# A change to a kernel

A Trainium2 kernel in raw Bass. Each change is traced through the code before it is run; then its result is given, and at the end why.

## The inputs

From the reference program:

~~~python
D_MODEL = 1024
BATCH = 1
SEQ = 512
DEPTH = 1
MEM_LEN = 256
HEAD_DIM = 64
EPS = 1e-6
A_HEADS = 6
A_PATTERNS = ((128, 1), (512, 4), (2048, 16))
N_BUCKETS = 32
REL_MAX_DIST = 2048
B_HEADS = 4
B_KEY_DIM = 64
B_VAL_DIM = 96
B_CHUNK = 64
C_HEADS = 4
N_EXPERTS = 64
TOP_K = 8
N_GROUPS = 8
TOPK_GROUPS = 4
EXPERT_HIDDEN = 256
SHARED_HIDDEN = 256
ROUTED_SCALE = 2.5
MOE_BLOCK = 128
A_WIDTH = A_HEADS * HEAD_DIM
B_QK_WIDTH = B_HEADS * B_KEY_DIM
B_WIDTH = B_HEADS * B_VAL_DIM
C_WIDTH = C_HEADS * HEAD_DIM
N_BRANCHES = 3
IN_SPLITS = (A_WIDTH, A_WIDTH, A_WIDTH, B_QK_WIDTH, B_QK_WIDTH, B_WIDTH, B_WIDTH, C_WIDTH, N_BRANCHES * D_MODEL)
IN_WIDTH = sum(IN_SPLITS)
kernel_name = 'hybrid_dilated_hgrn2_memxattn_moe_block'
_drawn_inputs = setup_inputs
def setup_inputs(seed: int = 0) -> dict:
    key = jax.random.key(seed)
    ks = jax.random.split(key, 24)
    f32 = jnp.float32
    def nrm(k, shape, scale):
        return jax.random.normal(k, shape, f32) * scale
    def gain(k, shape):
        return 1.0 + 0.02 * jax.random.normal(k, shape, f32)
    L = DEPTH
    return {
        'x': nrm(ks[0], (BATCH, SEQ, D_MODEL), 1.0),
        'mem': nrm(ks[1], (BATCH, MEM_LEN, D_MODEL), 1.0),
        'attn_norm_g': gain(ks[2], (L, D_MODEL)),
        'w_in': nrm(ks[3], (L, D_MODEL, IN_WIDTH), D_MODEL ** -0.5),
        'q_norm_a': gain(ks[4], (L, HEAD_DIM)),
        'k_norm_a': gain(ks[5], (L, HEAD_DIM)),
        'rel_bias': nrm(ks[6], (N_BUCKETS, A_HEADS), 0.1),
        'lb_logits': nrm(ks[7], (DEPTH + 1, B_QK_WIDTH), 0.5),
        'out_norm_b': gain(ks[8], (L, B_WIDTH)),
        'mem_norm_g': gain(ks[9], (L, D_MODEL)),
        'w_mem_kv': nrm(ks[10], (L, D_MODEL, 2 * C_WIDTH), D_MODEL ** -0.5),
        'q_norm_c': gain(ks[11], (L, HEAD_DIM)),
        'k_norm_c': gain(ks[12], (L, HEAD_DIM)),
        'w_branch_a': nrm(ks[13], (L, A_WIDTH, D_MODEL), A_WIDTH ** -0.5),
        'w_branch_b': nrm(ks[14], (L, B_WIDTH, D_MODEL), B_WIDTH ** -0.5),
        'w_branch_c': nrm(ks[15], (L, C_WIDTH, D_MODEL), C_WIDTH ** -0.5),
        'w_out': nrm(ks[16], (L, D_MODEL, D_MODEL), D_MODEL ** -0.5),
        'ffn_norm_g': gain(ks[17], (L, D_MODEL)),
        'w_router': nrm(ks[18], (L, D_MODEL, N_EXPERTS), D_MODEL ** -0.5),
        'router_bias': nrm(ks[19], (L, N_EXPERTS), 0.01),
        'w_exp_up': nrm(ks[20], (L, N_EXPERTS, D_MODEL, 2 * EXPERT_HIDDEN), D_MODEL ** -0.5),
        'w_exp_down': nrm(ks[21], (L, N_EXPERTS, EXPERT_HIDDEN, D_MODEL), EXPERT_HIDDEN ** -0.5),
        'w_shared_up': nrm(ks[22], (L, D_MODEL, 2 * SHARED_HIDDEN), D_MODEL ** -0.5),
        'w_shared_down': nrm(ks[23], (L, SHARED_HIDDEN, D_MODEL), SHARED_HIDDEN ** -0.5),
    }
def setup_inputs(seed=0):
    import zlib
    import numpy as np
    out = dict(_drawn_inputs(seed))
    spreads = {}
    factors = {'q_norm_a': 3.409, 'mem_norm_g': 2.954, 'q_norm_c': 3.559}
    for name, (base, spread) in spreads.items():
        noise = np.random.default_rng([zlib.crc32(name.encode()), seed]).standard_normal(out[name].shape)
        drawn = base * np.exp(spread * noise) if base else spread * noise
        out[name] = __import__('jax').numpy.asarray(drawn.astype(out[name].dtype))
    for name, factor in factors.items():
        out[name] = (out[name] * factor).astype(out[name].dtype)
    return out
~~~

## The kernel

This version passes the check below. Parts that the changes do not touch are left out, as marked.

~~~python
from contextlib import ExitStack
import numpy as np
import concourse.bass as bass
from concourse import mybir
F32 = mybir.dt.float32
F32R = mybir.dt.float32r
I32 = mybir.dt.int32
U32 = mybir.dt.uint32
ALU = mybir.AluOpType
ACT = mybir.ActivationFunctionType
AX = mybir.AxisListType
P = 128
D, T, M = 1024, 512, 256
KD, NT, NM = D // P, T // P, M // P
HD = 64
AW, BK, BV, CW = 6 * HD, 4 * HD, 4 * 96, 4 * HD
VD = 96
EPS = 1e-6
LEVELS = 7
E, FH = 64, 256
# ... lines 21 to 23 left out
SPAN = T + P
QA, KA, VA, QB, IB, OG, QC, GATES = 0, 384, 768, 1152, 1664, 2048, 2432, 2688
A_PAIRS, C_PAIRS = 3, 2
# ... lines 27 to 38 stand in the diff
    level = np.where(c >= r, np.bitwise_xor(r, c), 1000)
    square = np.stack([r == c, r + c == P - 1, np.broadcast_to(c, (P, P)), r < c, np.ones((P, P)), level], 1)
    d = T - 1 - np.arange(SPAN)
    times = ((d >= 0) & (d <= 128)).astype(int) + ((d >= 0) & (d % 4 == 0)) + ((d >= 0) & (d % 16 == 0))
    far = 16 + (np.log(np.maximum(d, 1).astype(np.float32) / np.float32(16)) / np.float32(np.log(128.0))
                * np.float32(16)).astype(np.int32)
# ... lines 45 to 52 stand in the diff
    }
def ahead(n, last):
    return min(max(BLOCKS * (TURN - n) - LEAD, 0), BLOCKS) if last else BLOCKS
def view(a, *shape):
    names = "abcd"[:len(shape)]
    return a if len(shape) == 1 else a.rearrange(
        f"p ({' '.join(names)}) -> p {' '.join(names)}", **dict(zip(names[1:], shape[1:])))
def bcast(a, *shape):
    return a.broadcast_to(list(shape))
def build(nc, io, out, const, u_dram, table_dram, debug=None):
    ctx = ExitStack()
    with ctx:
        def sem(name):
# ... lines 66 to 70 left out
        def at(offset, *shape):
            return view(arena[:, offset:offset + int(np.prod(shape))], *shape)
        def take(*shape):
            offset = top[0]
            top[0] += int(np.prod(shape))
            assert top[0] <= words, top[0]
# ... lines 77 to 82 stand in the diff
        x_at = take(NT, D)
        x_tok = at(x_at, NT, D)
        hT_at = take(KD, T)
        bias_at = take(6, T)
        bias = at(bias_at, 6, T)
        ring_at = take(3, KD, T)
        gates_at = take(3 * KD, T)
# ... lines 90 to 94 left out
        ib_at, og_at = take(NT, BV), take(NT, BV)
        ib, og = at(ib_at, NT, BV), at(og_at, NT, BV)
        qc = at(take(NT, CW), NT, CW)
        staging_at = take(2, NT, P)
# ... lines 99 to 101 left out
        logits_at = take(2, T)
# ... lines 103 to 127 left out
        ro = [at(ib_at + n * 256, NT, E) for n in range(16)]
        (score, choice, masked, masked2, picked, weight, place) = ro[0:7]
        router_bias = at(ib_at + 11 * 256, E)
        rs = at(ib_at + 11 * 256 + E, 1024)
        def rounded(name, offset, *shape):
            n = int(np.prod(shape))
            tensor = nc.alloc_sbuf_tensor_at(name, [P, n], F32R, offset=arena_base + 4 * offset)
            return view(tensor[:, 0:n], *shape)
# ... lines 136 to 145 left out
        s_down_w = at(logits_at, 2, D)
        front_raw = [arena[:, ring_at + 2048 * n:ring_at + 2048 * (n + 1)] for n in range(2)]
# ... lines 148 to 168 stand in the diff
        eps = small[:, 298:299]
        ps = [ctx.enter_context(nc.psum_tensor(f"bank{n}", [P, 512], F32)) for n in range(8)]
        c_in = [sem(f"const_in{n}") for n in range(12)]
        x_in = [sem(f"x_in{t}") for t in range(NT)]
        mem_in = sem("mem_in")
        front_in = [sem(f"front_in{s}") for s in range(2)]
        front_high, front_low, front_used = map(sem, ("front_high", "front_low", "front_used"))
        f_done, f_high, f_low, gains_done, gains_out = map(sem, ("f_done", "f_high", "f_low", "gains_done", "gains_out"))
# ... lines 177 to 179 left out
        v_step = sem("v_step")
# ... lines 181 to 188 left out
        qk_done, max_ready, exp_done, pT_done, pT_out, pv_done, y_done = map(
            sem, ("qk_done", "max_ready", "exp_done", "pT_done", "pT_out", "pv_done", "y_done"))
        gate_done, gate_tanh, gate_out = map(sem, ("gate_done", "gate_tanh", "gate_out"))
        x_again, s_down_in = sem("x_again"), sem("s_down_in")
        yT_done, yT_high, yT_low, mix_done, mix_taken, mixed, mixT_high, mixT_low = map(
            sem, ("yT_done", "yT_high", "yT_low", "mix_done", "mix_taken", "mixed", "mixT_high", "mixT_low"))
        x1_done, x1_ready, x1_squared, x1_rooted, u_ready = map(sem, ("x1_done", "x1_ready", "x1_squared", "x1_rooted", "u_ready"))
        u_stored, uT_done, uT_high, uT_low, router_high, router_low = map(
            sem, ("u_stored", "uT_done", "uT_high", "uT_low", "router_high", "router_low"))
        r_done, r_tanh, r_turned, picked_ready, place_done, routed = map(sem, ("r_done", "r_tanh", "r_turned", "picked_ready", "place_done", "routed"))
        s_up, s_tanhed, s_hidden, s_hidT_done, s_hidT_out, s_down, out_ready, out_stored = map(
# ... lines 200 to 211 stand in the diff
        def block_shape(w):
            if w < G0:
# ... lines 214 to 228 left out
        for kind, k in plan:
            if kind == "group":
                units += [(groups[k][0], t) for t in range(tiles_of.get(groups[k][0], NT))]
            elif kind not in ("level", "increments"):
                units.append((kind, k))
        number = {u: n for n, u in enumerate(units)}
# ... lines 235 to 240 stand in the diff
            if w < G0:
                return (unit_done, group_done(w // 2)) if w % 2 else (front_used, w // 2 + 1)
# ... lines 243 to 249 left out
        def _(sp):
            for t in range(NT):
                sp.dma_start(x_tok[:, t, :], io["x"][0, t * P:(t + 1) * P, :]).then_inc(x_in[t], 16)
            for name, r0 in (("attn_norm_g", 0), ("mem_norm_g", 8), ("lb_logits", 20)):
                src = io[name].rearrange("a (k p) -> (a k) p", p=P)
# ... lines 255 to 286 left out
            for h in range(6):
                src = bass.AP(table_dram.tensor, h * SPAN, [[1, P], [1, T]])
# ... lines 289 to 292 left out
            with sp.Fori(0, (B0 - G0) // 2 - 1) as i:
                for q in range(2):
                    sp.wait_ge(front_low, i * 2 + (G0 + q + 1))
                    src = w_in[:, :, bass.ds(i * 512 + (GATES + 256 * (q + 2)), 256)]
                    sp.dma_start(raw_block(G0 + q), src).then_inc(front_in[q], 16)
# ... lines 298 to 300 left out
            sp.wait_ge(max_ready, A_PAIRS * UNITS)
            sp.dma_start(ffn_gain, bcast(io["ffn_norm_g"], P, D)).then_inc(c_in[11], 16)
# ... lines 303 to 309 stand in the diff
                sp.wait_ge(u_ready, t + 1)
                sp.dma_start(u_dram[t * P:(t + 1) * P, :], u_tok[:, t, :]).then_inc(u_stored, 16)
            sp.wait_ge(x1_done, 2 * NT)
# ... lines 313 to 351 left out
        def _(pool):
            pool.memset(eps, EPS).then_inc(c_in[8], 1)
            pool.wait_ge(c_in[8], 1)
            pool.memset(rel[32:33, :], 1.0).then_inc(c_in[8], 1)
            for n, name in enumerate(("q_norm_a", "k_norm_a", "q_norm_c", "k_norm_c")):
                for half in range(2):
                    pool.dma_start(gain_rows[16 + n:17 + n, half * HD:(half + 1) * HD], io[name]).then_inc(c_in[1], 16)
# ... lines 359 to 419 stand in the diff
                return nc.scalar.activation(o, i, ACT.Copy, **kw)
            def high_block(w):
                if w >= S0:
                    act.wait_ge(*((mixed, KD) if w == S0 else (x1_done, 2 * NT)))
# ... lines 424 to 433 left out
            nc.scalar.activation(small[:, 6:10], small[:, 0:4], ACT.Sqrt, bias=eps,
                                 scale=1.0 / D).then_inc(x_rooted, 1)
# ... lines 436 to 585 left out
            for t in range(NT):
# ... lines 587 to 590 left out
                nc.scalar.activation(small[:, 6 + t:7 + t], small[:, t:t + 1], ACT.Sqrt, bias=eps,
                                     scale=1.0 / D).then_inc(x1_rooted, 1)
# ... lines 593 to 599 left out
            nc.scalar.activation(r_sig[0:E, :], ps[4][0:E, :], ACT.Tanh, scale=0.5).then_inc(r_tanh, 1)
            for t in range(NT):
                act.wait_ge(s_up, t + 1)
                nc.scalar.activation(s_hid[:, t, :], ps[t][:, 0:FH], ACT.Tanh, scale=0.5).then_inc(s_tanhed, 1)
            def shared():
                for t in range(NT):
                    act.wait_ge(s_hidT_done, t + 1)
# ... lines 607 to 621 stand in the diff
                act.wait_ge(gT_done, m + 1)
                for half in range(2):
                    copy(gatheredT[:, n % 2, 0, 4 * half:4 * half + 4, :],
                         view(ps[half][:, 0:4 * ROWS], 4, ROWS)).then_inc(gT_high, 1)
            def gate_tanh_of(n, m, used):
                act.wait_ge(block_used, used)
                nc.scalar.activation(e_tanh[0:ROWS, n % 2, :], ps[2 + 3 * (n % 2)][0:ROWS, 0:FH], ACT.Tanh,
                                     scale=0.5).then_inc(tanh_done, 1)
# ... lines 630 to 635 left out
            def expert(n, m, u, round0, start=False, last=False):
                q, blocks = BLOCKS * n + LEAD, ahead(n, last)
                act.wait_ge(hidT_done, m + 1)
                copy(hidT[:, n % 2, 0, :], ps[3][:, 0:2 * ROWS]).then_inc(hidT_high, 1)
                if not start:
                    result(n + 1, m - 1, u + 2)
                for j in range(min(blocks, 2)):
                    high(q + j, u + (LEAD + j), round0)
                if not last or n + 1 < TURN:
                    gate_tanh_of(n + 1, m + 1, u + 4)
                if not last or n + 2 < TURN:
# ... lines 647 to 657 stand in the diff
                high(3, u0 + 3, rounds)
                gate_tanh_of(0, m0, u0 + 2)
                high_tokens(1, m0 + 1)
                high(4, u0 + 4, rounds)
                for n in range(TURN):
                    expert(n, m0 + n, u0 + BLOCKS * n, rounds, start=n == 0)
                with act.Fori(1, E // TURN - 1) as g:
                    for n in range(TURN):
                        expert(n, m0 + (g * TURN + n), u0 + (g * (BLOCKS * TURN) + BLOCKS * n), rounds + g * 2)
                last = E - TURN
                for n in range(TURN):
                    expert(n, m0 + (last + n), u0 + BLOCKS * (last + n), rounds + last // 2, last=True)
                result(TURN - 1, m0 + (E - 1), u0 + BLOCKS * E)
            expert_pass(0, 0, 0, shared)
            fullest = act.value_load(most_i[0:1, 0:1], min_val=0, max_val=T)
# ... lines 673 to 679 stand in the diff
            steps = [0]
            def then(ins):
                steps[0] += 1
                ins.then_inc(v_step, 1)
                dve.wait_ge(v_step, steps[0])
# ... lines 685 to 867 left out
                def then(ins):
                    k[0] += 1
                    ins.then_inc(v_step, 1)
                    dve.wait_ge(v_step, base + k[0])
# ... lines 872 to 965 left out
            def shared_hidden(t):
                dve.wait_ge(s_tanhed, t + 1)
                then(v.scalar_tensor_tensor(s_hid[:, t, :], s_hid[:, t, :], 1.0, ps[t][:, 0:FH], ALU.add, ALU.mult))
                v.scalar_tensor_tensor(s_hid[:, t, :], s_hid[:, t, :], 0.5, ps[t][:, FH:2 * FH], ALU.mult,
                                       ALU.mult).then_inc(s_hidden, 1)
            def shared():
                def take_down(t):
                    for half in range(2):
                        dve.wait_ge(s_down, 2 * t + half + 1)
                        x_v = x_tok[:, t, half * 512:(half + 1) * 512]
                        ins = v.tensor_tensor(x_v, x_v, ps[(2 * t + half) % 4][:, :], ALU.add)
                        if half:
# ... lines 978 to 991 stand in the diff
            best = view(rs[:, 0:256], NT * GROUPS, 8)
            for n in range(NT * GROUPS):
# ... lines 994 to 1026 left out
            v.tensor_scalar(picked, masked2, 2 * MASKED, None, ALU.is_lt).then_inc(picked_ready, 1)
            dve.wait_ge(picked_ready, 1)
            then(v.tensor_tensor(weight, score, picked, ALU.mult))
# ... lines 1030 to 1048 stand in the diff
                v.tensor_tensor(both[:, 1], raw[q % RAW], both[:, 0].bitcast(F32), ALU.subtract).then_inc(low_done, 1)
            def low_tokens(n, m):
                for half in range(2):
                    dve.wait_ge(gT_high, m * 2 + half + 1)
# ... lines 1053 to 1081 stand in the diff
                q, blocks = BLOCKS * n + LEAD, ahead(n, last)
                dve.wait_ge(hidT_high, m + 1)
                parts = hidT[:, n % 2, :, :]
# ... lines 1085 to 1124 stand in the diff
                    expert(n, m0 + n, n, u0 + BLOCKS * n)
                with dve.Fori(1, E // TURN - 1) as g:
                    for n in range(TURN):
                        expert(n, m0 + (g * TURN + n), g * TURN + n, u0 + (g * (BLOCKS * TURN) + BLOCKS * n))
# ... lines 1129 to 1142 stand in the diff
            tr = nc.tensor.transpose
            def products(bank, left, right, first, last):
                for q, (a, b) in enumerate(((0, 0), (1, 0), (0, 1))):
                    ins = mm(bank, left[a], right[b], start=first and q == 0, stop=last and q == 2)
                return ins
            def feature_major(f):
                if f >= 4:
                    pe.wait_ge(f_low, f - 3)
                src, tiles, k = (xn, NT, f) if f < KD else (mem, NM, f - KD)
# ... lines 1152 to 1154 left out
            def group(g, n):
                name, _, width = groups[g]
# ... lines 1157 to 1401 left out
            def shared():
                def turn_hidden(t):
                    pe.wait_ge(s_hidden, t + 1)
                    if t == 0:
                        pe.wait_ge(routed, 1)
                    elif t >= 2:
                        pe.wait_ge(s_hidT_out, t - 1)
                    for f in range(2):
                        last = tr(ps[6 - t % 2][:, f * P:(f + 1) * P], s_hid[:, t, f * P:(f + 1) * P], ident)
# ... lines 1411 to 1437 stand in the diff
                    last = tr(ps[k // 4][:, (k % 4) * ROWS:(k % 4 + 1) * ROWS], gathered[0:ROWS, n % 2, k * P:(k + 1) * P],
                              ident[0:ROWS, 0:ROWS])
                last.then_inc(gT_done, 1)
            def up(n, m, u):
                pe.wait_ge(gT_low, m * 2 + 2)
                for j in range(2):
                    pe.wait_ge(low_done, u + (j + 1))
                    both = split[(BLOCKS * n + j) % SPLIT]
                    for kk in range(4):
                        k = 4 * j + kk
# ... lines 1448 to 1460 stand in the diff
                    transpose_tokens(n + 2, m + 2, turn + (n + 2) // 2)
                pe.wait_ge(low_done, u + 3)
                pe.wait_ge(hidT_low, m + 1)
                if not isinstance(m, int) or m >= 1:
                    pe.wait_ge(y_ready, m)
                both = split[(BLOCKS * n + 2) % SPLIT]
                for half in range(2):
                    for f in range(2):
# ... lines 1469 to 1499 stand in the diff
def kernel(**inputs):
    import concourse.bacc as _bacc
    from concourse.bass_utils import run_bass_kernel_spmd as _run
    nc = _bacc.Bacc("TRN2", target_bir_lowering=False, num_devices=1)
    arrays, io, const = {}, {}, {}
    inputs["w_branches"] = np.concatenate([np.asarray(inputs[f"w_branch_{n}"])[0] for n in "abc"], 0)
    for name in _INS:
        a = np.ascontiguousarray(inputs[name])
        arrays[f"in_{name}_dram"] = a
        io[name] = nc.dram_tensor(f"in_{name}_dram", a.shape, mybir.dt.from_np(a.dtype), kind="ExternalInput").ap()
    for name, a in shape_constants().items():
        arrays[f"const_{name}_dram"] = a
        const[name] = nc.dram_tensor(f"const_{name}_dram", a.shape, mybir.dt.from_np(a.dtype), kind="ExternalInput").ap()
    out = nc.dram_tensor("out_0_dram", (1, T, D), F32, kind="ExternalOutput").ap()
    u_dram = nc.dram_tensor("u_rows", (T, D), F32).ap()
    table_dram = nc.dram_tensor("distance_table", (6, SPAN), F32).ap()
# ... lines 1516 to 1518 left out
~~~

## The check

Each version is built for the chip and then run in the instruction-level simulator with its race detector on. The run must end, and the outputs must be finite and agree with the reference within bounds. A version can fail by a data race, a semaphore race, a deadlock, NaN or inf, wrong values, a read of memory that it has not written, or a refusal by the build. The simulator fills memory that was never written with NaN and refuses most reads of bytes that still belong to an earlier tile.

## Change 1, to the kernel above

~~~diff
--- before.py
+++ after.py
@@ -27,12 +27,17 @@
 UNITS = 2 * NT
 EARLY = 3 * KD - (A_PAIRS + C_PAIRS) * UNITS // 2
 ROWS = 96
+DMA_ENGINES = 16
+SHARE = ROWS // DMA_ENGINES
 PASSES = -(-T // ROWS)
 TURN = 4
 BLOCKS = 3
 RAW, SPLIT = 6, 6
 LEAD = 5
 NO_TOKEN = 4096.0
+PER = P // DMA_ENGINES
+SETS = E // PER
+TO_INT = 12582912.0
 def shape_constants():
     i = np.arange(P)
     r, c = i[:, None], i[None, :]
@@ -45,8 +50,14 @@
     bucket = np.where(d < 16, d, np.minimum(far, 31))
     hot = (bucket[None, :] == np.arange(32)[:, None]) & (times > 0)[None, :]
     last = np.where(times > 0, np.log(np.maximum(times, 1)), MASKED)
-    tokens = np.stack([i + P * t - NO_TOKEN for t in range(NT)], 1)
+    tokens = np.stack([i + P * t - NO_TOKEN for t in range(NT) for _ in range(SETS)], 1)
+    engine, turn, share = np.arange(DMA_ENGINES), np.arange(TURN), np.arange(SHARE)
+    dealt_to = (engine[None, :] - turn[:, None] * (DMA_ENGINES // TURN)) % DMA_ENGINES
+    own = i[:, None] // DMA_ENGINES == np.arange(P // DMA_ENGINES)[None, :]
+    fold = np.arange(ROWS)[None, None, :] == (i[:, None] % DMA_ENGINES * SHARE + share[None, :])[:, :, None]
+    deal = np.concatenate([fold.reshape(P, SHARE * ROWS), np.broadcast_to(dealt_to.reshape(1, -1), (P, TURN * DMA_ENGINES)), own], 1)
     return {
+        "deal": np.ascontiguousarray(deal, dtype=np.float32),
         "square": np.ascontiguousarray(square, dtype=np.float32),
         "bucket": np.concatenate([hot, last[None, :]], 0).astype(np.float32),
         "tokens": np.ascontiguousarray(tokens, dtype=np.float32),
@@ -77,6 +88,8 @@
             return offset
         square = at(take(6, P), 6, P)
         ident, flip, counting, before, ones, level = (square[:, n, :] for n in range(6))
+        index = at(take(E), E).bitcast(U32)
+        slot_w = at(take(E), E)
         gains = at(take(32), 32)
         lb = at(take(8), 8)
         small = at(take(320), 320)
@@ -148,21 +161,29 @@
         front_split = [rounded(f"front_split{n}", ring_at + 4096 * (n + 1), 2, 2048) for n in range(2)]
         s_up_split = [rounded(f"s_up_split{n}", o, 2, 2048) for n, o in enumerate((gates_at + 8192, gates_at))]
         r_sig = at(ib_at + 2 * 256, T)
-        route_in = rounded("route_in", ib_at + 7 * 256, NT, E, 4)
+        w_high = rounded("w_high", ib_at + 7 * 256, NT, E)
+        w_low = ro[8]
+        p_hi, p_lo = ro[2], ro[3]
+        deal_in = at(bias_at + 2048, SHARE * ROWS + TURN * DMA_ENGINES + PER)
+        fold = rounded("fold", logits_at + 2048, SHARE, ROWS)
+        deal_more = at(logits_at + 2048 + SHARE * ROWS, TURN * DMA_ENGINES + PER)
+        dealt_to = view(deal_more[:, 0:TURN * DMA_ENGINES], TURN, DMA_ENGINES)
+        own = deal_more[:, TURN * DMA_ENGINES:TURN * DMA_ENGINES + PER]
+        lo_hot = rounded("lo_hot", gates_at + 4096, NT, E, DMA_ENGINES)
+        half_words = 2 * SETS * SHARE * 3 * PER
+        hi_hot = [rounded(f"hi_hot{h}", o, 2 * SETS, SHARE * 3, PER)
+                  for h, o in enumerate((bias_at, staging_at + 2 * D - half_words))]
+        own_part = rounded("own_part", ib_at, SHARE, 3, E)
         raw = [at(ring_at + 2048 * n, 4, 512) for n in (2, 3, 4, 5, 0, 1)]
         split = [rounded(f"split{n}", o, 2, 4, 512) for n, o in
                  enumerate((gates_at, gates_at + 4096, gates_at + 8192, hT_at, ka_at, x_at))]
         gathered = at(staging_at, 2, D)
         y_out = at(logits_at, 2, D)
-        select = rounded("select", logits_at + 2048, 2, NT, ROWS)
         gatheredT = rounded("gatheredT", bias_at, 2, 2, KD, ROWS)
-        hidT = rounded("hidT", logits_at + 2048 + 2 * NT * ROWS, 2, 2, 2 * ROWS)
+        hidT = rounded("hidT", logits_at + 2048 + 768, 2, 2, 2 * ROWS)
         hid = at(qa_at, 2, FH)
         e_tanh = at(qa_at + 512, 2, FH)
         e_act = at(qa_at + 1024, 2, FH)
-        index = small[:, 300:304].bitcast(U32)
-        add_index = small[:, 292:296].bitcast(U32)
-        slot_w = small[:, 304:308]
         most = small[:, 308:309]
         most_i = small[:, 309:310].bitcast(I32)
         rel = small[:, 312:318]
@@ -200,12 +221,13 @@
             sem, ("s_up", "s_tanhed", "s_hidden", "s_hidT_done", "s_hidT_out", "s_down", "out_ready", "out_stored"))
         raw_in = [sem(f"raw_in{s}") for s in range(RAW)]
         high_done, low_done, block_used = sem("high_done"), sem("low_done"), sem("block_used")
-        sel_ready, route_done, index_ready = map(sem, ("sel_ready", "route_done", "index_ready"))
+        place_split, hot_ready, set_done, own_ready, folded, index_ready = map(
+            sem, ("place_split", "hot_ready", "set_done", "own_ready", "folded", "index_ready"))
         gather_in = [sem(f"gather_in{n}") for n in range(2)]
         gT_done, gT_high, gT_low = map(sem, ("gT_done", "gT_high", "gT_low"))
         tanh_done, act_ready, hid_ready, hidT_done, hidT_high, hidT_low = map(
             sem, ("tanh_done", "act_ready", "hid_ready", "hidT_done", "hidT_high", "hidT_low"))
-        y_ready, added, cleared = map(sem, ("y_ready", "added", "cleared"))
+        y_ready, added = map(sem, ("y_ready", "added"))
         groups = [("qf", QB, 512), ("qa", QA, AW), ("ka", KA, AW), ("va", VA, AW), ("ib", IB, BV), ("og", OG, BV),
                   ("kv", None, 2 * CW), ("qc", QC, CW)]
         G0, B0, O0, S0 = 16, 28, 32, 36
@@ -235,6 +257,10 @@
         token_major = {"qa": (qa, AW), "ka": (ka, AW), "va": (va, AW), "ib": (ib, BV), "og": (og, BV), "qc": (qc, CW)}
         def group_done(g):
             return number[groups[g][0], tiles_of.get(groups[g][0], NT) - 1] + 1
+        def one(e):
+            return slice(e, e + 1) if isinstance(e, int) else bass.ds(e, 1)
+        def set_bank(g):
+            return ((ps[4], 144 * g), (ps[7], 144 * (g - 3)), (ps[6 - g % 2], 256))[min(g // 3, 2)]
         def score_at(c, h):
             return (c // 2 * 2 + h % 2) * 4 + c % 2 * 2 + h // 2
         def used(w):
@@ -303,7 +329,8 @@
             sp.dma_start(x_tok[:, :, :], io["x"][0].rearrange("(t p) d -> p t d", p=P)).then_inc(x_again, 16)
             sp.wait_ge(yT_done, KD)
             sp.dma_start(router_bias, bcast(io["router_bias"], P, E)).then_inc(c_in[9], 16)
-            sp.dma_start(rs[:, 616:620], const["tokens"]).then_inc(c_in[9], 16)
+            sp.dma_start(rs[:, 616:616 + NT * SETS], const["tokens"]).then_inc(c_in[9], 16)
+            sp.dma_start(deal_in, const["deal"]).then_inc(c_in[9], 16)
             for w in range(O0, S0 + 2):
                 load_block(w)
             for t in range(NT):
@@ -359,61 +386,41 @@
             pool.dma_start(rel[0:32, :], io["rel_bias"]).then_inc(c_in[5], 16)
             pool.dma_start(bucket[0:33, :], const["bucket"]).then_inc(c_in[6], 16)
             pool.dma_start(out_norm, bcast(io["out_norm_b"], P, BV)).then_inc(c_in[7], 16)
-            pool.wait_ge(y_done, (A_PAIRS + C_PAIRS) * UNITS)
-            pool.wait_ge(x1_done, 2 * NT)
-            pool.memset(gathered[:, :, :], 0.0).then_inc(cleared, 1)
             bound = pool.to_reg(T - 1)
-            count = pool.alloc_register("experts_done")
-            target = pool.alloc_register("wait_value")
             out_rows = out.rearrange("a t d -> (a t) d")
-            def wait_count(semaphore, scale, plus):
-                pool.reg_mul(target, count, scale) if scale != 1 else pool.reg_mov(target, count)
-                pool.reg_add(target, target, plus)
-                pool.wait_ge(cleared, 1)
-                pool.wait_ge(semaphore, target)
-            def gather(n, ahead):
-                wait_count(index_ready, 1, ahead + 1)
-                if ahead >= 2:
-                    wait_count(gT_done, 1, ahead - 1)
-                pool.indirect_dma_start(gathered[0:ROWS, n % 2, :], None, u_dram,
-                                        bass.IndirectOffsetOnAxis(ap=index[0:ROWS, n % 4:n % 4 + 1], axis=0),
-                                        bounds_check=bound, oob_is_err=False).then_inc(gather_in[n % 2], 16)
-            def scatter(n, first=False):
-                wait_count(y_ready, 1, 1)
-                if not first:
-                    wait_count(added, 16, 0)
-                pool.indirect_dma_start(out_rows, bass.IndirectOffsetOnAxis(ap=add_index[0:ROWS, n % 4:n % 4 + 1], axis=0),
-                                        y_out[0:ROWS, n % 2, :], None, bounds_check=bound, oob_is_err=False,
+            def gather(e, r):
+                if e >= 2:
+                    pool.wait_ge(gT_done, r * E + (e - 1))
+                pool.wait_ge(index_ready, 1)
+                pool.indirect_dma_start(gathered[0:ROWS, e % 2, :], None, u_dram,
+                                        bass.IndirectOffsetOnAxis(ap=index[0:ROWS, e:e + 1], axis=0),
+                                        bounds_check=bound, oob_is_err=False).then_inc(gather_in[e % 2], 16)
+            def scatter(e, r):
+                pool.wait_ge(y_ready, r * E + (e + 1))
+                if not isinstance(r, int) or e >= 1:
+                    pool.wait_ge(added, r * (16 * E) + 16 * e)
+                pool.wait_ge(index_ready, 1)
+                pool.indirect_dma_start(out_rows, bass.IndirectOffsetOnAxis(ap=index[0:ROWS, e:e + 1], axis=0),
+                                        y_out[0:ROWS, e % 2, :], None, bounds_check=bound, oob_is_err=False,
                                         compute_op=ALU.add).then_inc(added, 16)
-                pool.reg_add(count, count, 1)
-            def expert_pass(first):
-                gather(0, 0)
-                gather(1, 1)
-                gather(2, 2)
-                for n in range(TURN):
-                    gather(n + 3, 3)
-                    if first and n == 0:
+            def expert_pass(r):
+                pool.wait_ge(index_ready, r + 1)
+                for e in range(3):
+                    gather(e, r)
+                for e in range(E):
+                    if e + 3 < E:
+                        gather(e + 3, r)
+                    if isinstance(r, int) and e == 0:
                         pool.wait_ge(out_stored, 16 * NT)
-                    scatter(n, first and n == 0)
-                with pool.Fori(1, E // TURN - 1):
-                    for n in range(TURN):
-                        gather(n + 3, 3)
-                        scatter(n)
-                for n in range(TURN):
-                    if n + 3 < TURN:
-                        gather(n + 3, 3)
-                    scatter(n)
-            pool.reg_mov(count, 0)
-            pool.wait_ge(cleared, 1)
+                    scatter(e, r)
+                pool.wait_ge(added, (r + 1) * (16 * E))
             pool.wait_ge(u_stored, 16 * NT)
-            expert_pass(True)
+            expert_pass(0)
             fullest = pool.value_load(most_i[0:1, 0:1], min_val=0, max_val=T)
-            pool.wait_ge(added, 16 * E)
             with pool.If(fullest > ROWS):
                 with pool.Fori(1, PASSES) as r:
                     with pool.If(fullest > r * ROWS):
-                        expert_pass(False)
-                        wait_count(added, 16, 0)
+                        expert_pass(r)
         @block.scalar
         def _(act):
             def copy(o, i, **kw):
@@ -607,15 +614,16 @@
                     if t >= 2:
                         act.wait_ge(s_down, 2 * (t - 1))
                     copy(s_hidT[t % 2], ps[6 - t % 2][:, 0:2 * P]).then_inc(s_hidT_out, 1)
-                    if t < 2:
-                        high(t, t, 0)
+                    if t == 0:
+                        high(0, 0, 0)
+                    elif t == 2:
+                        act.wait_ge(set_done, 1)
+                        high(1, 1, 0)
             def high(q, u, round0):
                 if isinstance(u, int) and u < SPLIT:
                     free = ((s_up, NT), (u_stored, 16 * NT), (s_up, NT), (s_up, NT), (s_up, NT),
                             (out_stored, 16 * NT))[u]
                     act.wait_ge(*free)
-                    if u == 1:
-                        act.wait_ge(uT_done, NT)
                 act.wait_ge(raw_in[q % RAW], round0 * 16 + 16 * (q // RAW + 1))
                 copy(split[q % SPLIT][:, 0], raw[q % RAW]).then_inc(high_done, 1)
             def high_tokens(n, m):
@@ -647,11 +655,12 @@
                     high_tokens(n + 2, m + 2)
                 if blocks > 2:
                     high(q + 2, u + (LEAD + 2), round0)
-            def expert_pass(m0, u0, rounds, between=None):
+            def expert_pass(m0, u0, rounds, between=None, r=0):
                 if between:
                     between()
                 else:
                     high(0, u0, rounds)
+                    act.wait_ge(set_done, r + 1)
                     high(1, u0 + 1, rounds)
                 high_tokens(0, m0)
                 high(2, u0 + 2, rounds)
@@ -673,7 +682,7 @@
             with act.If(fullest > ROWS):
                 with act.Fori(1, PASSES) as r:
                     with act.If(fullest > r * ROWS):
-                        expert_pass(r * E, r * (BLOCKS * E), r * (E // 2))
+                        expert_pass(r * E, r * (BLOCKS * E), r * (E // 2), r=r)
         @block.vector
         def _(dve):
             v = nc.vector
@@ -978,14 +987,18 @@
                             ins.then_inc(out_ready, 1)
                         else:
                             then(ins)
-                for t in range(NT):
-                    if t < 2:
-                        low(t, t)
-                    if t > 0:
-                        take_down(t - 1)
-                take_down(NT - 1)
+                take_down(0)
+                own_parts(0)
+                low(0, 0)
+                read_deal(0)
+                take_down(1)
+                low(1, 1)
+                take_down(2)
+                take_down(3)
+            dve.wait_ge(c_in[9], 48)
+            v.tensor_copy(fold, view(deal_in[:, 0:SHARE * ROWS], SHARE, ROWS))
+            v.tensor_copy(deal_more, deal_in[:, SHARE * ROWS:SHARE * ROWS + TURN * DMA_ENGINES + PER])
             dve.wait_ge(r_turned, 1)
-            dve.wait_ge(c_in[9], 32)
             r_ps = view(ps[5][:, 0:NT * E], NT, E)
             then(v.tensor_scalar(score, r_ps, 0.5, 0.5, ALU.mult, ALU.add))
             then(v.tensor_tensor(choice, score, bcast(router_bias[:, None, :], P, NT, E), ALU.add))
@@ -1030,19 +1043,53 @@
             then(v.tensor_reduce(rs[:, 608:612], weight, AX.X, ALU.add))
             then(v.reciprocal(rs[:, 612:616], rs[:, 608:612]))
             then(v.tensor_scalar(rs[:, 612:616], rs[:, 612:616], ROUTED_SCALE, None, ALU.mult))
-            then(v.memset(route_in.bitcast(F32), 0.0))
-            for t in range(NT):
-                v.tensor_scalar(route_in[:, t, :, 0], picked[:, t, :], 0.0, rs[:, 616 + t:617 + t], ALU.mult, ALU.add)
+            for t in range(NT):
                 last = v.tensor_scalar(weight[:, t, :], weight[:, t, :], rs[:, 612 + t:613 + t], 0.5, ALU.mult, ALU.mult)
             then(last)
-            then(v.tensor_copy(route_in[:, :, :, 1], weight))
-            then(v.tensor_tensor(route_in[:, :, :, 2], weight, route_in[:, :, :, 1].bitcast(F32), ALU.subtract))
+            then(v.tensor_copy(w_high, weight))
+            then(v.tensor_tensor(w_low, weight, w_high.bitcast(F32), ALU.subtract))
             dve.wait_ge(place_done, 1)
             p_v = view(ps[4][:, 256:256 + NT * E], NT, E)
             then(v.scalar_tensor_tensor(place, p_v, 1.0, picked, ALU.add, ALU.mult))
-            then(v.tensor_scalar(place, place, -1.0, None, ALU.add))
             then(v.tensor_reduce(most, ps[5][:, 256:256 + E], AX.X, ALU.max))
             v.tensor_copy(most_i, most).then_inc(routed, 1)
+            def split_place(r, shift):
+                def split_step(n, ins):
+                    ins.then_inc(place_split, 1)
+                    dve.wait_ge(place_split, r * 5 + n)
+                split_step(1, v.tensor_scalar(place, place, shift, None, ALU.add))
+                split_step(2, v.tensor_scalar(p_hi, place, 1.0 / DMA_ENGINES, -15.0 / 32.0, ALU.mult, ALU.add))
+                split_step(3, v.tensor_scalar(p_hi, p_hi, TO_INT, None, ALU.add))
+                split_step(4, v.tensor_scalar(p_hi, p_hi, -TO_INT, None, ALU.add))
+                split_step(5, v.scalar_tensor_tensor(p_lo, p_hi, -float(DMA_ENGINES), place, ALU.mult, ALU.add))
+            def engine_hot(t):
+                to = bcast(dealt_to[:, None, :, :], P, E // TURN, TURN, DMA_ENGINES)
+                lo = bcast(p_lo[:, t, :].rearrange("p (g n) -> p g n", n=TURN)[:, :, :, None], P, E // TURN, TURN, DMA_ENGINES)
+                v.tensor_tensor(lo_hot[:, t].rearrange("p (g n) s -> p g n s", n=TURN), to, lo, ALU.is_equal)
+            def share_hot(h):
+                def pair(a):
+                    return a[:, 2 * h:2 * h + 2, :].rearrange("p t (g e) -> p (t g) e", e=PER)
+                tokens = bcast(rs[:, 616 + 2 * SETS * h:616 + 2 * SETS * (h + 1), None], P, 2 * SETS, PER)
+                for k in range(SHARE):
+                    v.scalar_tensor_tensor(hi_hot[h][:, :, 3 * k, :], pair(p_hi), float(k), tokens, ALU.is_equal, ALU.mult)
+                    v.scalar_tensor_tensor(hi_hot[h][:, :, 3 * k + 1, :], pair(p_hi), float(k), pair(w_high.bitcast(F32)), ALU.is_equal,
+                                           ALU.mult)
+                    last = v.scalar_tensor_tensor(hi_hot[h][:, :, 3 * k + 2, :], pair(p_hi), float(k), pair(w_low), ALU.is_equal, ALU.mult)
+                last.then_inc(hot_ready, 1)
+            def own_parts(r):
+                dve.wait_ge(set_done, r + 1)
+                for g, sets in ((0, 3), (3, 3), (6, 1), (7, 1)):
+                    bank, c0 = set_bank(g)
+                    src = view(bank[:, c0:c0 + sets * 144], sets, SHARE * 3, PER)
+                    dst = own_part.rearrange("p k v (g e) -> p g (k v) e", e=PER)[:, g:g + sets]
+                    last = v.tensor_tensor(dst, src, bcast(own[:, None, None, :], P, sets, SHARE * 3, PER), ALU.mult)
+                last.then_inc(own_ready, 1)
+            def read_deal(r):
+                dve.wait_ge(folded, r + 1)
+                if not isinstance(r, int):
+                    dve.wait_ge(added, r * (16 * E))
+                v.tensor_reduce(slot_w[0:ROWS, :], ps[7][0:ROWS, E:3 * E].rearrange("p (v e) -> p e v", v=2), AX.X, ALU.add)
+                v.tensor_scalar(index[0:ROWS, :], ps[7][0:ROWS, 0:E], NO_TOKEN, None, ALU.add).then_inc(index_ready, 1)
             def low(q, u):
                 dve.wait_ge(high_done, u + 1)
                 both = split[q % SPLIT]
@@ -1053,29 +1100,14 @@
                     parts = gatheredT[:, n % 2, :, 4 * half:4 * half + 4, :]
                     v.tensor_tensor(parts[:, 1], view(ps[half][:, 0:4 * ROWS], 4, ROWS), parts[:, 0].bitcast(F32),
                                     ALU.subtract).then_inc(gT_low, 1)
-            def read_route(n, m):
-                dve.wait_ge(route_done, m + 1)
-                if not isinstance(m, int) or m >= 4:
-                    dve.wait_ge(gT_done, m - 3)
-                v.tensor_reduce(slot_w[0:ROWS, n % 4:n % 4 + 1], ps[7][0:ROWS, 1:3], AX.X, ALU.add)
-                v.tensor_scalar(index[0:ROWS, n % 4:n % 4 + 1], ps[7][0:ROWS, 0:1], NO_TOKEN, None,
-                                ALU.add).then_inc(index_ready, 1)
-            def choose(n, m, e):
-                if not isinstance(m, int) or m >= 2:
-                    dve.wait_ge(route_done, m - 1)
-                v.tensor_tensor(select[:, n % 2, :, :], bcast(counting[:, None, 0:ROWS], P, NT, ROWS),
-                                bcast(place[:, :, bass.ds(e, 1)], P, NT, ROWS), ALU.is_equal).then_inc(sel_ready, 1)
-            def hidden(n, m):
+            def hidden(n, m, e):
                 bank = ps[2 + 3 * (n % 2)]
                 dve.wait_ge(tanh_done, m + 1)
                 v.scalar_tensor_tensor(e_act[0:ROWS, n % 2, :], e_tanh[0:ROWS, n % 2, :], 1.0, bank[0:ROWS, 0:FH], ALU.add,
                                        ALU.mult).then_inc(act_ready, 1)
-                if not isinstance(m, int) or m >= 4:
-                    dve.wait_ge(added, m * 16 - 48)
-                v.tensor_copy(add_index[0:ROWS, n % 4:n % 4 + 1], index[0:ROWS, n % 4:n % 4 + 1])
                 dve.wait_ge(act_ready, m + 1)
                 v.scalar_tensor_tensor(hid[0:ROWS, n % 2, :].rearrange("p (k f) -> p f k", k=2),
-                                       e_act[0:ROWS, n % 2, :].rearrange("p (f k) -> p f k", k=2), slot_w[0:ROWS, n % 4:n % 4 + 1],
+                                       e_act[0:ROWS, n % 2, :].rearrange("p (f k) -> p f k", k=2), slot_w[0:ROWS, one(e)],
                                        bank[0:ROWS, FH:2 * FH].rearrange("p (f k) -> p f k", k=2), ALU.mult,
                                        ALU.mult).then_inc(hid_ready, 1)
             def expert(n, m, e, u, last=False):
@@ -1085,40 +1117,45 @@
                 v.tensor_tensor(parts[:, 1], ps[3][:, 0:2 * ROWS], parts[:, 0].bitcast(F32), ALU.subtract).then_inc(hidT_low, 1)
                 if blocks > 0:
                     low(q, u + LEAD)
-                if not last or n + 3 < TURN:
-                    read_route(n + 3, m + 3)
-                if not last:
-                    choose(n + 4, m + 4, e + 4)
                 if blocks > 1:
                     low(q + 1, u + (LEAD + 1))
                 if not last or n + 1 < TURN:
-                    hidden(n + 1, m + 1)
+                    hidden(n + 1, m + 1, e + 1)
                 if not last or n + 2 < TURN:
                     low_tokens(n + 2, m + 2)
                 if blocks > 2:
                     low(q + 2, u + (LEAD + 2))
-            def expert_pass(m0, u0, between=None):
-                choose(0, m0, 0)
-                choose(1, m0 + 1, 1)
-                if between:
+            def expert_pass(m0, u0, r=0):
+                if isinstance(r, int):
+                    split_place(0, -1.0)
+                    dve.wait_ge(u_stored, 16 * NT)
+                    dve.wait_ge(uT_done, NT)
+                    engine_hot(0)
+                    engine_hot(1)
                     shared_hidden(0)
                     shared_hidden(1)
-                read_route(0, m0)
-                read_route(1, m0 + 1)
-                choose(2, m0 + 2, 2)
-                if between:
+                    engine_hot(2)
+                    engine_hot(3)
                     shared_hidden(2)
+                    share_hot(0)
                     shared_hidden(3)
-                    between()
+                    share_hot(1)
+                    shared()
                 else:
+                    split_place(r, -float(ROWS))
+                    dve.wait_ge(block_used, r * (BLOCKS * E))
+                    for t in range(NT):
+                        engine_hot(t)
+                    share_hot(0)
+                    share_hot(1)
+                    own_parts(r)
+                    read_deal(r)
                     low(0, u0)
                     low(1, u0 + 1)
                 low_tokens(0, m0)
-                read_route(2, m0 + 2)
-                choose(3, m0 + 3, 3)
                 low(2, u0 + 2)
                 low(3, u0 + 3)
-                hidden(0, m0)
+                hidden(0, m0, 0)
                 low_tokens(1, m0 + 1)
                 low(4, u0 + 4)
                 for n in range(TURN):
@@ -1129,14 +1166,12 @@
                 last = E - TURN
                 for n in range(TURN):
                     expert(n, m0 + (last + n), last + n, u0 + BLOCKS * (last + n), True)
-            expert_pass(0, 0, shared)
+            expert_pass(0, 0)
             fullest = dve.value_load(most_i[0:1, 0:1], min_val=0, max_val=T)
             with dve.If(fullest > ROWS):
                 with dve.Fori(1, PASSES) as r:
                     with dve.If(fullest > r * ROWS):
-                        v.tensor_scalar(place, place, -float(ROWS), None, ALU.add).then_inc(v_step, 1)
-                        dve.wait_ge(v_step, r + steps[0])
-                        expert_pass(r * E, r * (BLOCKS * E))
+                        expert_pass(r * E, r * (BLOCKS * E), r)
         @block.tensor
         def _(pe):
             mm = nc.tensor.matmul
@@ -1411,27 +1446,40 @@
                     last.then_inc(s_hidT_done, 1)
                 pe.wait_ge(s_down_in, 16)
                 turn_hidden(0)
-                pe.wait_ge(s_hidden, NT)
                 for t in range(NT):
                     if t + 1 < NT:
                         turn_hidden(t + 1)
                     pe.wait_ge(s_hidT_out, t + 1)
-                    if t >= 2:
+                    if t < 2:
+                        pe.wait_ge(s_hidden, 2 * t + 2)
+                    else:
                         pe.wait_ge(out_ready, t - 1)
                     for half in range(2):
                         for f in range(2):
                             last = mm(ps[(2 * t + half) % 4][:, :], s_hidT[t % 2][:, f * P:(f + 1) * P],
                                       s_down_w[:, f, half * 512:(half + 1) * 512], start=f == 0, stop=f == 1)
                         last.then_inc(s_down, 1)
+                    if t == 0:
+                        deal_sets(0)
+                    elif t == 1:
+                        deal_fold(0)
                 pe.wait_ge(out_ready, NT)
-            def route(n, m, e):
-                pe.wait_ge(sel_ready, m + 1)
-                if not isinstance(m, int) or m >= 1:
-                    pe.wait_ge(index_ready, m)
-                for t in range(NT):
-                    last = mm(ps[7][0:ROWS, 0:4], select[:, n % 2, t, :],
-                              route_in[:, t, bass.ds(e, 1), :].rearrange("p a b -> p (a b)"), start=t == 0, stop=t == NT - 1)
-                last.then_inc(route_done, 1)
+            def deal_sets(r):
+                pe.wait_ge(hot_ready, r * 2 + 2)
+                if not isinstance(r, int):
+                    pe.wait_ge(y_ready, r * E)
+                for g in range(SETS):
+                    bank, c0 = set_bank(g)
+                    for t in range(NT):
+                        last = mm(bank[:, c0:c0 + 144], lo_hot[:, t, PER * g:PER * (g + 1), :].rearrange("p e s -> p (e s)"),
+                                  hi_hot[t // 2][:, t % 2 * SETS + g].rearrange("p k e -> p (k e)"), start=t == 0, stop=t == NT - 1)
+                last.then_inc(set_done, 1)
+            def deal_fold(r):
+                pe.wait_ge(own_ready, r + 1)
+                for k in range(SHARE):
+                    last = mm(ps[7][0:ROWS, 0:3 * E], fold[:, k, :], own_part[:, k].rearrange("p v e -> p (v e)"),
+                              start=k == 0, stop=k == SHARE - 1)
+                last.then_inc(folded, 1)
             def transpose_tokens(n, m, turn):
                 pe.wait_ge(gather_in[n % 2], turn * 16 + 16)
                 for k in range(KD):
@@ -1448,13 +1496,11 @@
                         last = products(ps[2 + 3 * (n % 2)][0:ROWS, :], [gatheredT[:, n % 2, part, k, :] for part in range(2)],
                                         [both[:, part, kk, :] for part in range(2)], k == 0, k == KD - 1)
                     last.then_inc(block_used, 1)
-            def expert(n, m, e, u, turn, last_turn=False):
+            def expert(n, m, u, turn, last_turn=False):
                 pe.wait_ge(hid_ready, m + 1)
                 for f in range(2):
                     last = tr(ps[3][:, f * ROWS:(f + 1) * ROWS], hid[0:ROWS, n % 2, f * P:(f + 1) * P], ident[0:ROWS, 0:ROWS])
                 last.then_inc(hidT_done, 1)
-                if not last_turn or n + 3 < TURN:
-                    route(n + 3, m + 3, e + 3)
                 if not last_turn or n + 1 < TURN:
                     up(n + 1, m + 1, u + BLOCKS)
                 if not last_turn or n + 2 < TURN:
@@ -1469,31 +1515,30 @@
                         last = products(ps[4 + 2 * half][0:ROWS, :], [hidT[:, n % 2, part, f * ROWS:(f + 1) * ROWS] for part in range(2)],
                                         [both[:, part, 2 * f + half, :] for part in range(2)], f == 0, f == 1)
                 last.then_inc(block_used, 1)
-            def expert_pass(m0, u0, pair0, between=None):
-                route(0, m0, 0)
-                route(1, m0 + 1, 1)
-                if between:
+            def expert_pass(m0, u0, pair0, r=0):
+                if isinstance(r, int):
                     shared_up(NT - 1)
-                    between()
+                    shared()
+                else:
+                    deal_sets(r)
+                    deal_fold(r)
                 transpose_tokens(0, m0, pair0)
-                route(2, m0 + 2, 2)
                 up(0, m0, u0)
                 transpose_tokens(1, m0 + 1, pair0)
                 for n in range(TURN):
-                    expert(n, m0 + n, n, u0 + BLOCKS * n, pair0)
+                    expert(n, m0 + n, u0 + BLOCKS * n, pair0)
                 with pe.Fori(1, E // TURN - 1) as g:
                     for n in range(TURN):
-                        expert(n, m0 + (g * TURN + n), g * TURN + n, u0 + (g * (BLOCKS * TURN) + BLOCKS * n),
-                               pair0 + g * (TURN // 2))
+                        expert(n, m0 + (g * TURN + n), u0 + (g * (BLOCKS * TURN) + BLOCKS * n), pair0 + g * (TURN // 2))
                 last = E - TURN
                 for n in range(TURN):
-                    expert(n, m0 + (last + n), last + n, u0 + BLOCKS * (last + n), pair0 + last // 2, True)
-            expert_pass(0, 0, 0, shared)
+                    expert(n, m0 + (last + n), u0 + BLOCKS * (last + n), pair0 + last // 2, True)
+            expert_pass(0, 0, 0)
             fullest = pe.value_load(most_i[0:1, 0:1], min_val=0, max_val=T)
             with pe.If(fullest > ROWS):
                 with pe.Fori(1, PASSES) as r:
                     with pe.If(fullest > r * ROWS):
-                        expert_pass(r * E, r * (BLOCKS * E), r * (E // 2))
+                        expert_pass(r * E, r * (BLOCKS * E), r * (E // 2), r)
 _INS = ['x', 'mem', 'attn_norm_g', 'w_in', 'q_norm_a', 'k_norm_a', 'rel_bias', 'lb_logits', 'out_norm_b',
         'mem_norm_g', 'w_mem_kv', 'q_norm_c', 'k_norm_c', 'w_branches', 'w_out',
         'ffn_norm_g', 'w_router', 'router_bias', 'w_exp_up', 'w_exp_down', 'w_shared_up', 'w_shared_down']
~~~

### Trace

1. Hunks in order.
- Constants: DMA_ENGINES 16, SHARE 6, PER 8, SETS 8; a `deal` constant of 576+64+8 = 648 columns; tokens become 32 columns.
- Allocation: `index` and `slot_w` of 64 words each, `w_high`, `w_low`, `p_hi`, `p_lo`, `deal_in`, `fold`, `deal_more`, `lo_hot`, `hi_hot`, `own_part`; `select` and `route_in` go.
- Semaphores: `place_split`, `hot_ready`, `set_done`, `own_ready`, `folded` arrive; `sel_ready`, `route_done`, `cleared` go.
- SP: a third DMA on c_in[9].
- Pool: static experts, the memset of `gathered` removed.
- ACT: high(1) moved behind set_done.
- DVE: split, hot matrices, own parts and deal read.
- PE: `deal_sets` and `deal_fold` inside `shared`, over ps[4], ps[7], ps[6], ps[5].

2. Does the arithmetic place tokens correctly? Place 0 gives -15/32, rounded to 0. Place 15 gives 15/32, also 0; place 16 gives 17/32, so 1. An unpicked entry is -1, giving hi -1 and lo 15, and no k in 0..5 matches. A later pass subtracts 96. Output partition is 16·(e mod 8)+s, `own` keeps the matching e, and `fold` sends (s,k) to row 6s+k, at most 95. Tokens, high and low weights land in ps[7] columns 0:64, 64:128 and 128:192, as `read_deal` expects. Empty slots give index 4096, above the bound 511.

3. Who fills unused rows of `gathered` with the memset gone? half_words = 2·8·18·8 = 2304, so hi_hot[1] runs from staging_at-256 to staging_at+2048. That covers both 1024-word slots with finite values. The gather follows index_ready, behind folded, own_ready and set_done. Skipped rows are finite and slot_w is 0, so their hidden rows vanish.

4. Overlaps in SBUF. lo_hot equals split[1]: DVE waits u_stored and uT_done before writing, and ACT waits set_done before high(1). Later passes wait block_used r·192. hi_hot[0] covers part of deal_in, which DVE has already copied. own_part takes ib_at words 0..1152, over p_hi and p_lo, but follows set_done; place at 1536, w_high at 1792 and w_low at 2048 survive. fold and deal_more end at logits_at+2696, below hidT at +2816. Earlier owners of deal_in's and fold's bytes stand partly in left-out lines; no fault is assumed there.

5. Do the waits close a cycle? DVE publishes hot_ready 2 before `take_down(0)`. PE does down(0), deal_sets, turn_hidden(2), down(1), deal_fold. DVE does take_down(0), own_parts, low(0), read_deal. ACT does copy 0, high(0), copy 1, copy 2, then waits set_done 1. Down(2) needs out_ready 1 and down(3) out_ready 2; each has an earlier producer. The reduced s_hidden waits are 2 before ps[0..1] and 4 before ps[2..3], which suffices.

6. Pool counts. gather(2) waits gT_done 1, gather(63) waits 62. scatter(0) waits y_ready 1, scatter(63) waits 64 and added 1008. Pass 1 starts from added 1024, and `read_deal` waits the same value before replacing index. c_in[9] gets 3·16 = 48, which is the value waited for.

7. PSUM banks: `set_bank` gives g 0..2 ps[4], g 3..5 ps[7], g 6 ps[6] columns 256:400, g 7 ps[5] columns 256:400. `turn_hidden(t)` uses `ps[6 - t % 2]` columns 0:256. The bytes are disjoint. PSUM, however, is shared by bank and quadrant: the Trainium skill, under PSUM bank collisions, says a TensorE write collides with another engine's read even at disjoint columns.

8. Is g 7 ordered against ACT's copy of hidden tile 1? PE issues turn_hidden(1) into ps[5], waits `s_hidT_out, t + 1` = 1, runs down(0), then deal_sets(0). That waits only `hot_ready, r * 2 + 2` = 2. ACT's `copy(s_hidT[t % 2], ps[6 - t % 2][:, 0:2 * P])` at t=1 comes after high(0), which waits raw_in, and it publishes s_hidT_out 2. hot_ready comes from DVE and depends on s_tanhed 4, not on s_hidT_out 2. So PE can write ps[5] while ACT reads ps[5]; no wait closes it.

9. Is g 6 ordered against turn_hidden(2)? After set_done 1, DVE's own_parts reads ps[6] 256:400. PE goes straight on at t=1 to turn_hidden(2), which waits s_hidden 3 and s_hidT_out 1, both possibly met already, and writes ps[6] 0:256. own_ready is waited for only later, in deal_fold. A PE write and a DVE read of one bank on all four quadrants are unordered. turn_hidden(3) on ps[5] does come after own_ready through deal_fold.

10. Do remaining bank uses close? deal_fold rewrites ps[7] after own_ready. In pass r deal_sets waits y_ready r·64, so the results in ps[4] and ps[6] have been taken, and PE has already waited hid_ready for ps[5]. read_deal follows folded. The two openings lie only in the first pass, where hidden transposes interleave with the deal.

11. Operands: own_parts has one PSUM input and one SBUF input, and the matmuls are 128 by 144 within one bank. These are legal. Values and deadlock trace clean. The first fault expected is the unordered sharing of ps[5] and ps[6] between PE and a reading engine. It needs a check at bank granularity, since the columns are disjoint, so the forecast is a bank conflict with real doubt.

Verdict before the run: it fails with a data race (chance of passing: 45 in 100).

### Result

The version failed with a data race.

~~~text
PsumBankConflict: PSUM bank conflict (core 0): PE WRITE(bank5) and the earlier Activation READ(bank5) both use PSUM bank 5, partitions 0-31, and nothing orders them: the earlier instruction is Activation instruction #286 and engine PE is only synchronized with Activation instructions through #284.
Prior Instruction I-2228 : ACT Activation wait:S[s_hidT_done]>=2 out=[dt.float32@arena_set+38376:[[53200, 128], [1, 256]]] in=[dt.float32@bank5_set:[[512, 128], [1, 256]], 0, 1, 0] func=ActivationFunctionType.Copy  update:S[s_hidT_out]++1
Current Instruction I-7543 :  PE Matmult out=[dt.float32@bank5_set+256:[[512, 128], [1, 144]]] in=[dt.float32r@hi_hot0_70_set+1008:[[2304, 128], [1, 144]], dt.float32r@lo_hot_69_set+896:[[4096, 128], [1, 128]]] start_tensor_calc=True stop_tensor_calc=False tile_size=(128, 128) tile_position=(0, 0) 
~~~

## Trying a fix

Step 8 found this: Activation instruction #286 is the copy of hidden tile 1 from bank5 columns 0:256, and PE, synchronized only through #284, writes g 7 at bank5+256. PE needs `s_hidT_out` 2 before `deal_sets(0)`. Step 9's bank 6 sibling needs `own_ready` 1 before `turn_hidden(2)`.

~~~diff
--- before.py
+++ after.py
@@ -1442,4 +1442,5 @@
                     elif t >= 2:
                         pe.wait_ge(s_hidT_out, t - 1)
+                        pe.wait_ge(own_ready, 1)
                     for f in range(2):
                         last = tr(ps[6 - t % 2][:, f * P:(f + 1) * P], s_hid[:, t, f * P:(f + 1) * P], ident)
@@ -1461,4 +1462,5 @@
                         last.then_inc(s_down, 1)
                     if t == 0:
+                        pe.wait_ge(s_hidT_out, 2)
                         deal_sets(0)
                     elif t == 1:
~~~

The second ACT copy needs only `s_hidT_done` 2, published before the new wait. `own_ready` 1 needs `s_down` 2 and `set_done` 1, both published before `turn_hidden(2)`, so neither wait closes a cycle. Both bank conflicts are then ordered, and no count changes. The remaining doubt is a second fault that the first hid, such as buffers whose earlier owners stand in left-out lines, or the later passes. Chance of passing: 77 in 100.

The patched version passed the check.

The run confirms that the patched version passes; it was not run on a chip. Neither wait was tested alone, so no run shows the bank 6 conflict, though the code leaves those accesses unordered. Both waits cure by ordering real accesses, giving up `deal_sets(0)` beside copy 1 and `turn_hidden(2)` beside `own_parts(0)`. "The second ACT copy needs only `s_hidT_done` 2" is false: `high(0, 0, 0)` precedes it, waiting for `s_up` and `raw_in[0]`.

## Why change 1 failed

The deciding rule is in the message and in the Trainium skill, "PSUM bank collisions": sharing counts per bank and quadrant, so disjoint columns do not help. Before the change, `shared` put only the hidden transposes into `ps[5]` and `ps[6]`, and the `s_hidT_out` wait in `turn_hidden` ordered them behind ACT's copies.

A chip could be harmed when the accesses overlap in time: that page reports error 1004 and wrong read data.

The trace in hindsight. The forecast was right. Step 8 decided it, on the bank rule cited in step 7.

Step 11 is false in "the matmuls are 128 by 144": that holds for `deal_sets`, while `deal_fold` writes `ps[7][0:ROWS, 0:3 * E]`, 96 by 192, still within one bank.

Step 9's second opening was never reported by a run, since the first message came earlier; the patched version orders it as well.

Step 10 is false in "The two openings": there are more. `own_parts(0)` also reads `ps[5]` and `ps[6]` with nothing to order it against ACT's reads in copies 1 and 2, and two engines reading one bank and quadrant collide as well. The same two waits order these pairs. The message settles step 11's doubt about bank granularity. Step 4 rested partly on left-out lines.

To carry over. When a change places a new matmul in the spare columns of a PSUM bank already in use, find for every other engine's access to that bank and quadrant the wait that orders it, because disjoint columns do not.
